# A change to a kernel

A Trainium2 kernel in Tile. Each change is traced through the code before it is run; then its result is given, and at the end why.

## The inputs

From the reference program:

~~~python
D_MODEL = 1024
BATCH = 1
SEQ = 1024
DEPTH = 1
GDN_HEADS = 4
GDN_HEAD_DIM = 128
GDN_WIDTH = GDN_HEADS * GDN_HEAD_DIM
GDN_CONV = 4
GDN_CHUNK = 64
DIL_HEADS = 8
DIL_HEAD_DIM = 64
DIL_WIDTH = DIL_HEADS * DIL_HEAD_DIM
DIL_PATTERNS = ((128, 1), (512, 4), (2048, 16))
BAND_BLOCK = 128
MIX_WIDTH = GDN_WIDTH + DIL_WIDTH
IN_COLS = 3 * GDN_WIDTH + GDN_WIDTH + 2 * GDN_HEADS + 3 * DIL_WIDTH
D_FF = 2816
FFN_CONV = 3
EPS = 1e-6
D_MIX = D_MODEL
D_A = D_MIX // 2
D_B = D_MIX - D_A
CHUNK = 128
H_A = 4
HD_A = D_A // H_A
H_B = 4
HD_B = D_B // H_B
CONV_W = 31
D_FF_2 = 4 * D_MODEL
IN_COLS_2 = 2 * D_A + 2 * D_B
_drawn_inputs = setup_inputs
def setup_inputs(seed=0):
    out = dict(first_inputs(seed))
    for name, value in second_inputs(seed + 1).items():
        if name != "x":
            out[name + "_2"] = value
    return out
def setup_inputs(seed=0):
    import zlib
    import numpy as np
    out = dict(_drawn_inputs(seed))
    spreads = {}
    factors = {'norm1_w': 3.159,
     'gdn_norm_w': 5.619,
     'norm2_w': 3.696,
     'sgu_ln_g_2': 4.012,
     'sgu_ln_b_2': 8.0,
     'conv_b_2': 3.793,
     'conv_ln_g_2': 2.751,
     'conv_ln_b_2': 7.267}
    for name, (base, spread) in spreads.items():
        noise = np.random.default_rng([zlib.crc32(name.encode()), seed]).standard_normal(out[name].shape)
        drawn = base * np.exp(spread * noise) if base else spread * noise
        out[name] = __import__('jax').numpy.asarray(drawn.astype(out[name].dtype))
    for name, factor in factors.items():
        out[name] = (out[name] * factor).astype(out[name].dtype)
    return out
~~~

## The kernel

This version passes the check below. Parts that the changes do not touch are left out, as marked.

~~~python
from collections import deque
from contextlib import ExitStack
import numpy as np
import concourse.bass as bass
import concourse.tile as tile
from concourse import mybir
from concourse._compat import with_exitstack
F32 = mybir.dt.float32
F32R = mybir.dt.float32r
BF16 = mybir.dt.bfloat16
AF = mybir.ActivationFunctionType
ALU = mybir.AluOpType
AX = mybir.AxisListType
P = 128
S = 1024
H = 512
D = 1024
NT = S // P
# ... lines 19 to 23 left out
NEG = -1.0e30
RWORDS = 28864
FWORDS = 20064
ROWS = [
# ... lines 28 to 32 left out
def shape_constants():
    i = np.arange(P)
    up = i[:, None] <= i[None, :]
    f = np.float32
    sq = [np.eye(P), up, np.repeat((i == P - 1)[:, None], P, 1)]
    for lv in range(7):
# ... lines 39 to 41 left out
        sq.append(-m.T.astype(f) if lv else m)
    diag = np.where(i[:, None] <= i[None, :], 0.0, NEG)
    prev = np.where(i[None, :] <= i[:, None], 0.0, NEG)
    back = i[None, :] - i[:, None]
    near = lambda lo, hi: (back >= lo) & (back <= hi)
    times = near(0, 64) * 1 + ((back >= 0) & (back % 2 == 0))
# ... lines 48 to 54 stand in the diff
    }
class Ev:
    def __init__(self):
        self.done, self.t = False, 0.0
    def set(self, t):
        self.done, self.t = True, t
def after(*evs):
    def cond():
        return max((e.t for e in evs), default=0.0) if all(e.done for e in evs) else -1.0
    return cond
class Task:
    def __init__(self, gen, prio, eng, t, seq):
        self.gen, self.prio, self.eng, self.t, self.seq = gen, prio, eng, t, seq
        self.cond = None
        self.done = Ev()
# ... lines 70 to 72 left out
class Weaver:
    LAT = {"PE": 200.0, "ACT": 140.0, "DVE": 130.0, "POOL": 80.0, "SP": 0.0}
# ... lines 75 to 81 left out
    STEP, SCP, WH = 2, 7, 7
    KP0, KP1, KP2, KP3 = 0, 0, 0, 3
    WIN, WINL, PW = 6000.0, 2500.0, 250.0
    def __init__(self):
        self.free = {k: 0.0 for k in self.LAT}
        self.tasks, self.seq = [], 0
        self.t, self.eng, self.end, self.hold = 0.0, None, None, False
    def spawn(self, gen, prio=5, eng="PE", t=None):
        self.seq += 1
        tk = Task(gen, prio, eng, self.ready() if t is None else t, self.seq)
        self.tasks.append(tk)
        return tk.done
    def ready(self, eng=None):
        if self.end is None:
            return self.t
        return self.end + self.LAT[self.eng] + (self.TOPE if eng == "PE" and self.eng in ("ACT", "DVE") else 0.0)
    def cost(self, eng, ns):
        if eng == "PE" and not self.warm:
            ns *= 2.0
        if self.eng is not None and eng != self.eng:
            self.t = max(self.t, self.ready(eng))
        start = max(self.free[eng], self.t)
        self.free[eng] = self.end = start + ns
        self.eng = eng
    def later(self, ns):
        self.t = self.ready() + ns
        self.eng, self.end = None, None
    def run(self):
        while self.tasks:
            now = self.free["PE"]
            best, key = None, None
            for tk in self.tasks:
# ... lines 114 to 119 left out
                st = max(t, self.free[tk.eng])
# ... lines 121 to 142 left out
class Ring:
    def __init__(self, slots):
        self.q = deque(slots)
    def get(self, eng):
        yield eng, lambda: self.q[0].t if self.q else -1.0
        return self.q.popleft()
    def put(self, slot, t):
        slot.t = t
        self.q.append(slot)
# ... lines 152 to 169 left out
        n, (_, b, x) = self.size(n), fit
# ... lines 171 to 194 left out
        self.hi, self.lo = (v3(b.ap, H) for b in bufs)
# ... lines 196 to 203 left out
def v3(ap, b):
    return ap.rearrange("p (a b) -> p a b", b=b)
class Prog(Weaver):
# ... lines 207 to 211 left out
    def dbg(self, name, ap, sl=None):
        if name in self.dump:
            self.nc.sync.dma_start(self.dump[name] if sl is None else self.dump[name][sl], ap)
    def mm(self, out, lhsT, rhs, start, stop, loose=False):
        n, m = cols(rhs), cols(lhsT)
        load = 112.0 if m > 64 else 56.0
        if rhs.dtype == F32:
            c = max(1.667 * n + 5.0, 2.0 * load)
        elif rhs.dtype == F32R:
            far = lhsT.ap[-1][0] > 1
            c = max(0.417 * n + 13.3, 240.0 if far else load)
        else:
            c = max(0.417 * n, 28.0)
        self.cost("PE", c)
        kw = {"skip_group_check": True} if loose else {}
        self.nc.tensor.matmul(out, lhsT, rhs, start=start, stop=stop, **kw)
# ... lines 228 to 238 left out
    def act(self, out, in_, func=AF.Copy, bias=None, scale=None, accum=None):
        kw = {}
        extra = 0.0
        if bias is not None:
            kw["bias"] = bias
            extra += 0.0 if isinstance(bias, float) else 93.0
        if scale is not None:
            kw["scale"] = scale
            extra += 0.0 if isinstance(scale, float) else 93.0
        if accum is not None:
            kw["accum_out"] = accum
            extra += 93.0
        self.cost("ACT", (52.0 if in_.space == bass.MemoryType.PSUM else 94.0) + 0.833 * cols(in_) + extra)
        self.nc.scalar.activation(out, in_, func, **kw)
    def tt(self, out, a, b, op):
        self.cost("DVE", 75.0 + 1.042 * cols(a))
        self.nc.vector.tensor_tensor(out, a, b, op)
    def ts(self, out, a, s1, op0, s2=None, op1=None):
        n = cols(a)
        self.cost("DVE", (189.0 + 0.521 * n) if n > 64 else (75.0 + 1.042 * n))
        if s2 is None:
            self.nc.vector.tensor_scalar(out, a, s1, None, op0)
        else:
            self.nc.vector.tensor_scalar(out, a, s1, s2, op0, op1)
    def stt(self, out, a, s, b, op0, op1):
        self.cost("DVE", 130.0 + 1.042 * cols(a))
        self.nc.vector.scalar_tensor_tensor(out, a, s, b, op0, op1)
    def vcopy(self, out, in_):
        self.cost("DVE", 75.0 + 1.042 * cols(in_))
        self.nc.vector.tensor_copy(out, in_)
    def ptt(self, out, a, b, op):
        self.cost("POOL", 75.0 + 2.25 * cols(a))
        self.nc.gpsimd.tensor_tensor(out, a, b, op)
    def dma(self, out, in_, nbytes=0):
        self.cost("SP", self.ISSUE)
# ... lines 274 to 279 stand in the diff
            t[0] += 1
        def go():
            fn()
            for t in toks:
                t[0] -= 1
            return
            yield
        return self.spawn(go(), prio, eng)
    def psum(self, name="ps"):
# ... lines 289 to 292 left out
        return self.ps.tile([P, H], F32, name="ps_" + name, tag="ps")
    def rstd(self, out, ss, scale):
        n = cols(ss)
        ms = self.sp.tile([P, 64], F32, name="ms", tag="ms")[:, :n]
        self.cost("POOL", 120.0 + 2.0 * n)
        self.nc.gpsimd.tensor_scalar(ms, ss, scale, EPS, ALU.mult, ALU.add)
        self.cost("POOL", 300.0 + 165.0 * n)
        self.nc.gpsimd.tensor_tensor(out, ms, self.nhalf.to_broadcast([P, n]), ALU.pow)
    def scal(self, name, n, bufs=4):
        return self.sp.tile([P, n], F32, name=name, tag="%s%d" % (name, n), bufs=bufs)
    def fring(self, n, words, kind="F"):
        b = [Buf(self.F if kind == "F" else self.R, words) for _ in range(n)]
# ... lines 305 to 309 left out
    def room(self, n, eng="SP", arena=None):
        arena = arena or self.F
        yield eng, lambda: 0.0 if arena.fits(n) else -1.0
        return Buf(arena, n)
# ... lines 314 to 317 left out
    def put(self, ring, slot):
        ring.put(slot, self.ready())
    def consts(self):
        nc, tc, a, ctx = self.nc, self.tc, self.a, self.ctx
        self.cp = cp = ctx.enter_context(tc.tile_pool(name="cst", bufs=1))
        self.ps = ctx.enter_context(tc.tile_pool(name="ps", bufs=8, space=bass.MemoryType.PSUM))
        self.sp = ctx.enter_context(tc.tile_pool(name="small", bufs=2))
        self.dr = ctx.enter_context(tc.tile_pool(name="dram", bufs=1, space=bass.MemoryType.DRAM))
# ... lines 326 to 337 left out
        self.band = cp.tile([P, 768], F32, name="band")
# ... lines 339 to 342 left out
    def consts2(self, ev):
        nc, a = self.nc, self.a
        nc.sync.dma_start(self.sqt[:, 1:10], a["c_sq"][:, P:10 * P].rearrange("p (m c) -> p m c", c=P))
        rows = sum(n for _, n in ROWS)
# ... lines 347 to 350 left out
        stg = yield from self.room(3 * P)
        st = v3(stg.ap, P)
        for g in range(3):
            top = min(P, rows - g * P)
            for name, n in ROWS:
                src = a[name]
                dims = " ".join("abcd"[:len(src.shape)])
                src = src.rearrange(dims + " -> (" + dims + ")").rearrange("(r c) -> r c", c=P)
                lo, hi = max(self.off[name], g * P), min(self.off[name] + n, (g + 1) * P)
                if lo < hi:
# ... lines 361 to 367 stand in the diff
            top = min(P, rows - g * P)
            pt = self.psum("prow")
            self.tp(pt[:, :top], st[:top, g, :])
            self.act(self.pcol[:, g * P:g * P + top], pt[:, :top])
        self.act(self.maskb, bs.ap)
        self.act(self.identb, self.ident)
        bs.give()
# ... lines 375 to 378 left out
    def wstream(self, srcs, raw, hl, out, prio=0):
        for src in srcs:
            rs = yield from raw.get("SP")
            k, n = src.shape[0] // P, src.shape[1]
            rt = v3(rs.ap[:, :k * n], n)
            self.dma(rt, src.rearrange("(k p) n -> p k n", p=P), k * P * n * 4)
            yield "ACT"
            hs = yield from hl.get("ACT")
            hi, lo = (v3(x[:, :k * n], n) for x in self.halves(hs.ap))
            self.act(hi, rt)
            yield "DVE"
            self.tt(lo, rt, hi.bitcast(F32), ALU.subtract)
            self.put(raw, rs)
            hs.hi, hs.lo = hi, lo
            hs.t = self.ready()
# ... lines 394 to 397 left out
    def stream(self, srcs, raw, hl, prio=0):
        q = deque()
        self.spawn(self.wstream(list(srcs), raw, hl, q), prio=prio, eng="SP", t=0.0)
# ... lines 401 to 403 left out
        for _ in range(n):
            ws.append((yield from self.pop(q)))
        return ws
    def pop(self, q, eng="PE"):
        yield eng, lambda: q[0].t if q else -1.0
        return q.popleft()
    def bcast(self, src):
        b = Buf(self.F, D)
        if len(src.shape) == 1:
            src = src.rearrange("(o d) -> o d", o=1)
# ... lines 414 to 424 left out
    def norm_tok(self, x, y, j, wb, dst, r=None, prio=None):
# ... lines 426 to 428 left out
        self.task.prio = prio or self.task.prio
# ... lines 430 to 452 left out
    def norm_half(self, evs, ys, yr, name, dst):
        yield "PE", after(*evs)
        for k in range(KD):
# ... lines 456 to 462 left out
            for q, s in enumerate(ys):
                self.tp(pt[:, q * P:(q + 1) * P], s.ap[:, k * P:(k + 1) * P])
            hi, lo = p.hi[:, k % 4], p.lo[:, k % 4]
            self.act(hi, pt, AF.Copy, scale=w)
            self.stt(lo, pt, w, hi.bitcast(F32), ALU.mult, ALU.subtract)
            if k < KD - 1:
                self.hold = True
# ... lines 470 to 472 left out
    def piece(self):
        return Piece([Buf(self.R, 4 * H) for _ in range(2)])
    def hbuf(self):
        return [self.piece() for _ in range(2)]
    def gemm_fm(self, ps, w, c0, h, ks=range(KD)):
# ... lines 478 to 480 left out
    def gemm_tm(self, ps, ws, h, j, n0=0, n1=H, ks=None):
        kk = [(w, q) for w in ws for q in range(w.hi.shape[1])]
        ts = slice(j * P, (j + 1) * P)
# ... lines 484 to 488 left out
    def in_steps(self, mms):
        for k, m in enumerate(mms):
            m()
            if (k + 1) % int(self.STEP) == 0:
                self.hold = True
                yield "PE"
    def proj1(self):
        a, nc = self.a, self.nc
        w_in = a["w_in"][0]
# ... lines 498 to 504 stand in the diff
        srcs = [w_in[:, c:c + 256] for c in range(0, 1536, 256)]
        srcs += [w_in[k * 512:(k + 1) * 512, 1536:2056] for k in range(2)]
        srcs += [w_in[:, c:c + 256] for c in (2056, 2568, 2312, 2824, 3080, 3336)]
        xr = self.fring(8, D)
        hT = [self.hbuf() for _ in range(2)]
        hev = []
        wb = None
        for hf in range(2):
            evs = []
            for j in range(4):
                s = yield from xr.get("SP")
                i = 4 * hf + j
                self.dma(s.ap, a["x"][0, i * P:(i + 1) * P, :], 524288)
                e = Ev()
                e.set(self.ready())
# ... lines 520 to 523 left out
                self.hold = True
# ... lines 525 to 527 left out
        self.spawn(self.drain(xr, 8), prio=4, eng="SP")
        rawr, accr, vsr = (Ring([]) for _ in range(3))
        def rings():
            for r, n, w in ((rawr, 3, 1028), (accr, 2, S), (vsr, 2, S)):
                yield from self.more(r, n, w)
# ... lines 533 to 537 left out
        self.spawn(rings(), prio=4, eng="SP", t=0.0)
        self.spawn(rest(), prio=4, eng="SP", t=self.ready())
        posts, drains = [], []
        first = True
        for part in range(3):
            for blk in range(2):
# ... lines 544 to 547 left out
                got = {}
                for mm, hf in ((0, 0), (1, 0), (0, 1), (1, 1)) if first else ((0, 0), (0, 1), (1, 0), (1, 1)):
# ... lines 550 to 553 left out
                    h, rs = blk * 2 + mm, got[mm]
# ... lines 555 to 564 left out
                first = False
                self.put(hl, w)
        drains += [self.spawn(self.drain(r, n, evs=list(posts)), prio=4, eng="SP") for r, n in ((rawr, 3), (accr, 2), (vsr, 2))]
        zev = Ev()
        self.scalars = self.spawn(self.gdn_scalars(list(posts), zev), prio=3, eng="SP")
        ws = yield from self.pops(q, 2)
        for i in range(NT):
            for n0 in (0, 260):
                ps = self.psum("z")
                self.gemm_tm(ps, ws, hT[i // 4], i % 4, n0, n0 + 260)
                s = yield from st.get("PE")
                def out(s=s, ps=ps, n0=n0, i=i):
                    n = min(260, 512 - n0)
                    self.act(s.ap[:, :n], ps[:, :n], AF.Silu)
                    if n0:
                        self.act(self.ab[:, i], ps[:, 252:260])
                    self.dma(self.zd[i * P:(i + 1) * P, n0:n0 + n], s.ap[:, :n])
                    self.put(st, s)
                e = self.evac("ACT", out)
                self.hold = True
# ... lines 585 to 587 left out
        self.spawn(self.tell(zev, [e]), prio=3, eng="SP")
        drains.append(self.spawn(self.drain(raw, 1), prio=4, eng="SP"))
        self.spawn(self.drain(hl, 2), prio=4, eng="SP")
        self.gdnev = self.spawn(self.gdn(drains), prio=int(self.GP), eng="PE")
        for blk in range(2):
            posts = []
            self.task.prio = int((self.QP0, self.QP1)[blk])
            for part in range(2):
                w = yield from self.pop(q)
                for mm in range(2):
                    m = blk * 2 + mm
                    for hf in range(2):
                        ps = self.psum("dil")
                        yield from self.in_steps([lambda k=k: self.gemm_fm(ps, w, mm * P, hT[hf], (k,)) for k in range(KD)])
# ... lines 602 to 616 stand in the diff
            self.spawn(self.tell(self.qkev[blk], list(posts)), prio=4, eng="SP")
        posts = []
        self.task.prio = int(self.VP)
        for n0 in (0, 256):
            w = yield from self.pop(q)
            for i in range(NT):
                ps = self.psum("dv")
                yield from self.in_steps([lambda k=k: self.gemm_tm(ps, [w], hT[i // 4], i % 4, 0, 256, ks=(k,)) for k in range(KD)])
                s = yield from st.get("PE")
                def out(s=s, ps=ps, i=i, n0=n0):
                    self.act(s.ap[:, :256], ps[:, :256])
                    self.dma(self.vd[i * P:(i + 1) * P, n0:n0 + 256], s.ap[:, :256])
                    self.put(st, s)
                posts.append(self.evac("ACT", out))
                self.hold = True
# ... lines 632 to 636 left out
        for r, n in ((raw, 1), (hl, 1), (st, 2)):
            self.spawn(self.drain(r, n), prio=4, eng="SP")
        self.spawn(self.tell(self.vev, posts), prio=4, eng="SP")
        self.task.prio = 8
    @staticmethod
    def tell(ev, evs):
        yield "SP", after(*evs)
        ev.set(max(e.t for e in evs))
    def norm1(self, s, xr, junk, j, wb, dst, ev, prio):
        yield "ACT", ev
        r = yield from self.rms(s.ap, junk.ap)
        yield from self.norm_tok(s.ap, s.ap, j, wb, dst, r, prio)
        self.put(xr, s)
    def conv4(self, part, h, rs, rawr, accr, vsr, e):
        yield "DVE", after(e)
        m = part * 4 + h
# ... lines 653 to 664 left out
        dst = (self.qf, self.kf, self.vf)[part]
# ... lines 666 to 677 left out
    def gdn_scalars(self, evs, zev):
# ... lines 679 to 684 left out
        rs = tb.ap[:, 9 * NC4:9 * NC4 + 64].rearrange("p (h c) -> p h c", c=NT)
# ... lines 686 to 703 left out
        beta, xa, e, s, s2, acc, g, gc, gl, ngc = (col(n) for n in ("beta", "xa", "e", "s", "s2", "acc", "g", "gc", "gl", "ngc"))
# ... lines 705 to 757 left out
    def gdn_intra(self, c, t):
        gs = self.gs
        K, Q, V, X, KEM, AT, LT, U, T, GKM = t
        E = KEM
        HH = range(GH)
        for dst, src in ((K, self.kf), (Q, self.qf), (V, self.vf)):
# ... lines 764 to 840 left out
        if c:
            pw = self.ps4("w")
# ... lines 843 to 846 left out
    def gdn(self, drains):
# ... lines 848 to 852 left out
        for sl in free.q:
            sl.ap = [v3(sl.buf.ap[:, j * 512:(j + 1) * 512], P) for j in range(10)]
        self.spawn(self.opiece(0, 0), prio=4, eng="SP")
# ... lines 856 to 867 left out
        self.spawn(feed(), prio=3, eng="SP")
# ... lines 869 to 871 left out
        for c in range(NT):
            yield "PE", after(done[c])
            Q, AT, KEM, WT, U, V = self.intra[c]
# ... lines 875 to 911 left out
    def gdn_out(self, c, po, o, og, z, zr):
# ... lines 913 to 917 left out
        self.cost("DVE", 600.0)
        self.nc.vector.tensor_reduce(so, osq, AX.X, ALU.add)
        self.tt(so, so, gs["sqs2"][:, c], ALU.mult)
# ... lines 921 to 923 left out
        for h in range(GH):
            self.stt(ob[:, h], po[:, h], ro[:, h:h + 1], zz[:, h], ALU.mult, ALU.mult)
# ... lines 926 to 931 left out
        hi, lo = (x[:, :, (c % 4) * P:(c % 4 + 1) * P] for x in self.oT[c // 4][0])
        w = self.par("gdn_norm_w", 0)
        self.act(hi, pt, AF.Copy, scale=w)
        self.stt(lo, pt, w, hi.bitcast(F32), ALU.mult, ALU.subtract)
    def opiece(self, hf, n):
        bufs = []
        for _ in range(2):
            bufs.append((yield from self.room(4 * H, arena=self.R)))
        self.op[hf][n] = p = Piece(bufs)
        self.oT[hf][n] = p.hi, p.lo
    def dil(self):
        nc = self.nc
        self.rd = self.dr.tile([8, S], F32, name="rd")
        self.md = self.dr.tile([8, 16 * P], F32, name="md")
        self.mf = [self.dr.tile([8, S], F32, name="mf%d" % x) for x in range(2)]
        sta, mov = Ring([]), Ring([])
        sta.bufs, mov.bufs = [], []
        yield "SP", after(self.gmem)
        mb = yield from self.room(2 * P)
# ... lines 951 to 957 stand in the diff
            s = Slot(b.ap)
            s.buf = b
            self.spawn(self.dil_aug(s, ring, ring is mov), prio=4, eng="ACT")
        def memory():
            yield from unit(mov)
            yield from unit(sta)
            yield from self.opiece(1, 0)
            for r in (sta, mov, sta, sta):
                yield from unit(r)
            for hf in range(2):
                yield from self.opiece(hf, 1)
        self.spawn(memory(), prio=4, eng="SP")
# ... lines 970 to 978 stand in the diff
                yield "SP"
            yield "SP", after(*maxs)
            mb.give()
        self.spawn(scan(), prio=9, eng="SP")
        vr, ptr, stage, recr = (Ring([]) for _ in range(4))
        def fill():
            for r, n, w in ((vr, 2, 1536), (ptr, int(self.PTR), H), (stage, 2, S), (recr, 1, S), (vr, 2, 1536), (self.wraw, 2, D)):
                yield from self.more(r, n, w)
            self.filled.set(0.0)
        self.spawn(fill(), prio=4, eng="SP")
        V = {}
        def loadv(pr):
            for pat in (0, 1):
                s = yield from vr.get("SP")
                vt = v3(s.ap, 192)
                self.cost("POOL", 500.0)
                nc.gpsimd.memset(vt[:, :, 64:128], 1.0)
                for hh in range(2):
                    src = self.vd[:, (2 * pr + hh) * 64:(2 * pr + hh + 1) * 64]
                    o = vt[:, :, hh * 128:hh * 128 + 64]
                    if pat == 0:
                        self.dma(o, src.rearrange("(b j) c -> j b c", j=P), 262144)
                    else:
                        self.dma(o, src.rearrange("(m x) c -> m x c", x=8), 262144)
                e = Ev()
                e.set(self.ready())
                V[pr, pat] = (vt, s, e)
                self.hold = True
                yield "SP"
        def allv():
            yield "SP", after(self.vev)
            for pr in range(4):
                yield from loadv(pr)
            yield from self.drain(vr, 4)
# ... lines 1013 to 1028 stand in the diff
        fins, last = [], []
        for pr in range(4):
            den, ob = [], {}
            for hh in (1, 0):
                h = 2 * pr + hh
                yield "SP", after(self.vev)
                last = [self.spawn(self.dil_pv(pr, hh, box, here[h], bb.ap, V, vr, ptr, stage, ob, mov, sta), prio=5, eng="PE")]
                den += last
                self.hold = True
                yield "SP"
            fins.append(self.spawn(self.dil_fin(pr, ob, den, stage, recr), prio=4, eng="SP"))
        yield "SP", after(*last)
        bb.give()
        for r, n in ((sta, 2), (mov, 1), (ptr, int(self.PTR))):
            yield from self.drain(r, n)
        yield "SP", after(*fins)
        for r, n in ((stage, 2), (recr, 1)):
            yield from self.drain(r, n)
    def drain(self, ring, n, eng="SP", evs=()):
        yield eng, after(*evs)
        for _ in range(n):
            s = yield from ring.get(eng)
            s.buf.give()
    def more(self, ring, n, words, arena=None):
        if not hasattr(ring, "bufs"):
            ring.bufs = []
        for _ in range(n):
            b = yield from self.room(words, arena=arena)
            ring.bufs.append(b)
            s = Slot(b.ap)
# ... lines 1059 to 1099 stand in the diff
                    j = junk[:, o:o + n]
                    w = band[:, 256 + o:512 + o] if c >= 8 else band[:, 256 - n:256]
                    self.cost("DVE", 80.0 + 1.042 * n)
                    nc.vector.tensor_tensor_reduce(j, ps[:, o:o + n], w, 1.0, -3.0e38, ALU.add, ALU.max, mt[:, c:c + 1])
            evs.append(self.evac("DVE", go, prio=int(self.SCANP)))
        if h > self.SCANO:
            yield "PE", after(self.gdone[h - 1 - int(self.SCANO)])
        for g in range(4):
# ... lines 1108 to 1110 left out
            for b in (2 * g, 2 * g + 1):
                kw, n = slice(max(b - 1, 0) * P, (b + 1) * P), 256 if b else 128
                scores(ps[:, o:o + n], q.ap, slice(b * P, (b + 1) * P), lambda t: t[:, kw])
                todo.append((o, n, b))
# ... lines 1115 to 1130 stand in the diff
        self.put(sta, q)
        self.put(mov, k)
        yield "PE", after(*evs)
        pt = self.psum("mt")
        self.tp(pt[0:16, 0:P], mt)
# ... lines 1136 to 1150 stand in the diff
        self.act(s.ap[64:128, S:2 * S], flat(slice(64, 128)), AF.Copy, scale=0.0)
        for r in () if moving else (64, 96):
            yield "ACT"
            self.act(s.ap[r:r + 1, S:2 * S], flat(slice(r, r + 1)), AF.Identity, bias=1.0, scale=0.0)
        self.put(ring, s)
# ... lines 1156 to 1168 stand in the diff
        yield "PE", after(e)
        kn, kr, q = box.pop(h)
        QA, QB = (q.ap[:, j * S:(j + 1) * S] for j in range(2))
        def back(ring, s):
            if h == int(self.WH):
# ... lines 1174 to 1176 left out
        loaded = lambda pat: lambda: V[pr, pat][2].t if (pr, pat) in V else -1.0
        second = not hh
        vs = [slice(0, 128), slice(64, 192)][hh]
        O = [self.psum("O"), self.psum("O")]
        def scores(o, t, kw, qw):
            self.mm(o, t[:, kw], qw(QA), True, False, True)
            self.mm(o, t[0:97, S + kw.start:S + kw.stop], qw(QB[0:97]), False, True, True)
        work = [(0, g) for g in range(4)] + [(1, g) for g in range(4)]
        pend, begun = deque(), set()
        def pv(s, out, v, p):
            self.mm(out, v, p, s not in begun, True, True)
            begun.add(s)
        def emit_s(pat, g):
            sl = yield from ptr.get("PE")
            ps = self.psum("T")
            n = 384 if pat == 0 and g == 3 else 512
            for x in range(2):
                b = 2 * g + x
                if pat == 0:
                    qw = slice(b * P, min((b + 2) * P, S))
                    scores(ps[:, 256 * x:256 * x + qw.stop - qw.start], kn.ap, slice(b * P, (b + 1) * P), lambda t: t[:, qw])
                else:
                    r = g + 4 * x
                    scores(ps[:, 256 * x:256 * x + 256], kr.ap, slice(r * P, (r + 1) * P), lambda t: self.eights(t, g))
            if g == 3:
                back(sta, kr if pat else kn)
                if pat:
                    back(mov, q)
                elif h == int(self.WH):
                    self.spawn(self.weights(2), prio=4, eng="SP")
            def band():
                d = sl.ap[:, :n]
                if pat:
                    self.tt(d, ps, mk[:, 256:768], ALU.add)
                elif n == 512:
                    m = mk[:, 0:256].rearrange("p (o c) -> p o c", o=1).to_broadcast([P, 2, 256])
                    self.tt(v3(d, 256), v3(ps, 256), m, ALU.add)
                else:
                    self.tt(d[:, 0:256], ps[:, 0:256], mk[:, 0:256], ALU.add)
                    self.tt(d[:, 256:n], ps[:, 256:n], mk[:, 0:P], ALU.add)
                self.act(d, d, AF.Exp)
            return sl, self.evac("DVE", band)
        def emit_pv(pat, g, sl):
            vt = V[pr, pat][0]
            for x in range(2):
# ... lines 1222 to 1230 stand in the diff
                    pv(g // 2, out, vt[:, g + 4 * x, vs], v3(sl.ap[:, 256 * x:256 * x + 256], P))
            self.put(ptr, sl)
        LA = int(self.LA)
        for it in work[:LA]:
            pend.append((it, (yield from emit_s(*it))))
            self.hold = True
            yield "PE"
        for it in work[LA:] + [None] * LA:
            (pat, g), (sl, ev) = pend.popleft()
            if not g:
                self.hold = True
                yield "PE", loaded(pat)
            yield "PE", after(ev)
            emit_pv(pat, g, sl)
            if second and g == 3:
                self.put(vr, V[pr, pat][1])
            if it is not None:
                pend.append((it, (yield from emit_s(*it))))
            self.hold = True
            yield "PE"
        st = yield from stage.get("PE")
        to = st.ap.rearrange("p (a s x) -> p s a x", a=2, s=2)
        self.act(to[:, 0], v3(O[0], 256))
        self.vcopy(to[:, 1], v3(O[1], 256))
# ... lines 1255 to 1270 stand in the diff
            self.tt(rs.ap[w], ob[hh].ap[w], rs.ap[w], ALU.mult)
        for st in ob.values():
            self.put(stage, st)
        yield "ACT"
        for hf in range(2):
            hi, lo = (x[:, pr, :].rearrange("p (l r) -> p l r", r=8) for x in self.oT[hf][1])
            src = rs.ap.rearrange("p (r l) -> p l r", r=8)[:, 64 * hf:64 * hf + 64, :]
            self.act(hi, src)
            self.tt(lo, src, hi.bitcast(F32), ALU.subtract)
        self.put(recr, rs)
    def sources(self):
        a = self.a
        def out(w):
            return [w[r:r + 256, n:n + H] for b in (0, H) for n in (0, H) for r in (b, b + 256)]
# ... lines 1285 to 1313 left out
        for _ in range(n):
            yield from self.grow()
    def grow(self, eng="SP"):
# ... lines 1317 to 1324 left out
        for hf in range(2):
# ... lines 1326 to 1339 left out
        for hf in range(2):
# ... lines 1341 to 1373 left out
        self.hold = True
    def ffn(self, x, h, hev, nf, np_, up, mid, tail, last):
        G = {}
        self.gT = Ring([self.unit() for _ in range(2)])
        def tile(i, last_, todo):
            kk = [(g, w) for ws, gs in todo for g, w in zip(gs, ws)]
            ts = slice(i * P, (i + 1) * P)
            for n in (0, H):
                ps = self.psum("dn")
                for q, (g, w) in enumerate(kk):
                    self.mm3(ps, g.hi[:, ts], g.lo[:, ts], w.hi[:, 0, n:n + H], w.lo[:, 0, n:n + H], q == 0, q == len(kk) - 1)
                e = self.evac("DVE", lambda xs=x[i][:, n:n + H], ps=ps: self.tt(xs, xs, ps, ALU.add))
                if n and last_:
                    last(i, after(e))
                self.hold = True
                yield "PE"
# ... lines 1390 to 1417 left out
        first = 2 // np_
        ws = yield from self.pops(self.wq, 2)
        for hf in range(2):
# ... lines 1421 to 1467 left out
    def split(self, g, src, lo=0, hi=S, hf=None):
# ... lines 1469 to 1489 left out
        self.spawn(fill(), prio=4, eng="SP")
        self.spawn(units(), prio=4, eng="SP")
# ... lines 1492 to 1497 left out
        def conv3(f, evs, g, hf=None):
# ... lines 1499 to 1584 left out
    def sgu_setup(self):
        a, nc = self.a, self.nc
        got = []
        for _ in range(4):
# ... lines 1589 to 1620 left out
        for lo, hi in cuts:
# ... lines 1622 to 1661 left out
        self.act(y, pb, AF.Silu, scale=self.par("conv_ln_g_2", m), bias=self.par("conv_ln_b_2", m))
        yield "ACT", after(self.lnev)
        hi, lo = (t[:, m] for t in self.oT[hf][1])
# ... lines 1665 to 1679 left out
        self.spawn(self.more(sig, 2, H), prio=4, eng="SP")
        self.cdone = [[Ev() for _ in range(4)] for _ in range(2)]
        W = {}
        for m, hf in ((0, 0), (1, 0), (0, 1), (1, 1), (2, 0), (2, 1), (3, 0), (3, 1)):
# ... lines 1684 to 1714 left out
    def block2(self, h, hev):
# ... lines 1716 to 1718 left out
        for _ in range(8):
# ... lines 1720 to 1724 left out
        self.spawn(self.more(tmp, 1, H), prio=4, eng="SP")
# ... lines 1726 to 1775 left out
        for hf in range(2):
# ... lines 1777 to 1791 left out
        for hf in range(2):
            self.op[hf][1] = self.piece()
            self.oT[hf][1] = (self.op[hf][1].hi, self.op[hf][1].lo)
        for _ in range(2):
# ... lines 1796 to 1808 left out
        for hf in range(2):
            self.spawn(reload(hf), prio=4, eng="SP")
        def ready(ab, hf):
            return after(*self.cdone[hf]) if ab else after(*sev[hf])
        yr = Ring([])
        def more():
            yield "SP", lambda: 0.0 if len(xb) == NT else -1.0
            yield from self.more(yr, 6, D)
        self.spawn(more(), prio=4, eng="SP")
# ... lines 1818 to 1820 left out
        self.spawn(self.drain(yr, 3, evs=hev4[1]), prio=4, eng="SP")
        fw = self.bcast(a["final_g_2"])
        sqr = Ring([])
        self.spawn(self.more(sqr, 2, S), prio=4, eng="SP")
# ... lines 1825 to 1865 left out
        p.spawn(p.main(), prio=8, eng="SP")
# ... lines 1867 to 1892 left out
~~~

## The check

Each version is built for the chip and then run in the instruction-level simulator with its race detector on. The run must end, and the outputs must be finite and agree with the reference within bounds. A version can fail by a data race, a semaphore race, a deadlock, NaN or inf, wrong values, a read of memory that it has not written, or a refusal by the build. The simulator fills memory that was never written with NaN and refuses most reads of bytes that still belong to an earlier tile. Tile gives a tile its slot at its first write; tiles of one tag take their slots in the order in which the code first writes them, while other ready work may be reordered; a deadlock over slots is found when the kernel is built.

## Change 1, to the kernel above

~~~diff
--- before.py
+++ after.py
@@ -48,7 +48,9 @@
     own = np.where(times > 0, np.log(np.maximum(times, 1)), NEG)
     fore, aft = (np.where(near(*x), 0.0, NEG) for x in ((1, 64), (0, 63)))
     top = np.minimum(own, 0.0)
-    band = np.concatenate([prev.T, diag.T, top.T, fore.T, aft.T, top.T, diag, prev, own, aft, fore, own], 1)
+    turn = i.reshape(16, 8).T.reshape(-1)
+    band = np.concatenate([prev.T[turn], diag.T[turn], top.T, fore.T, aft.T, top.T,
+                           diag[:, turn], prev[:, turn], own, aft, fore, own, diag], 1)
     return {
         "c_sq": np.concatenate([x.astype(f) for x in sq], 1),
         "c_band": band.astype(f),
@@ -274,6 +276,10 @@
         self.nc.sync.dma_start(out, in_)
         self.dmaq = max(self.dmaq, self.end + 650.0) + nbytes / 360.0
         self.end = self.dmaq + 900.0
+    def dma2(self, out, in_, nbytes=0):
+        self.cost("POOL", 800.0)
+        self.dq.dma_start(out, in_)
+        self.end += 1500.0 + nbytes / 200.0
     def evac(self, eng, fn, k=1, prio=1):
         toks = list(self.psq)[-k:]
         for t in toks:
@@ -361,7 +367,7 @@
                     self.dma(st[lo - g * P:hi - g * P, g, :], src[lo - self.off[name]:hi - self.off[name], :])
         self.hold = True
         bs = yield from self.room(P)
-        self.dma(bs.ap, a["c_band"][:, 768:896], 65536)
+        self.dma(bs.ap, a["c_band"][:, 1536:1664], 65536)
         self.dma(self.band, a["c_band"][:, 0:768], 393216)
         yield "PE", ev
         for g in range(3):
@@ -498,7 +504,9 @@
         d = lambda name, r, c: self.dr.tile([r, c], F32, name=name)
         self.qf, self.kf, self.vf = d("qf", 512, S), d("kf", 512, S), d("vf", 512, S)
         self.zd, self.vd = d("zd", S, 512), d("vd", S, 512)
-        self.qk = [[d(n + p, 512, S) for p in ("h", "l")] for n in ("q", "k")]
+        self.qs = self.dr.tile([8, P, S], F32, name="qs")
+        self.kh = [self.dr.tile([8, P, S], F32, name="kh%d" % x) for x in range(2)]
+        self.kl = [d("kl%d" % x, 512, S) for x in range(2)]
         self.ab = self.cp.tile([P, NT, 8], F32, name="ab")
         self.ssq = self.cp.tile([P, 8, NT], F32, name="ssq")
         raw, hl, st = self.fring(2, 2080), self.fring(3, 4160, "R"), self.fring(2, 1040)
@@ -602,15 +610,44 @@
                         s = yield from st.get("PE")
                         def out(s=s, ps=ps, part=part, m=m, hf=hf):
                             hi, lo = (s.ap[:, x * H:(x + 1) * H].bitcast(F32R) for x in range(2))
-                            self.act(hi, ps, AF.Copy, scale=(0.125, 1.0)[part])
-                            if part:
-                                self.tt(lo, ps, hi.bitcast(F32), ALU.subtract)
+                            eights = lambda t: t.rearrange("p (b m r) -> p b r m", r=8, m=16)
+                            rows = lambda t: t.rearrange("p (b r m) -> p b r m", r=8, m=16)
+                            c = slice(hf * H, hf * H + H)
+                            if not part:
+                                self.act(rows(hi), eights(ps))
+                                self.tt(rows(lo), eights(ps), rows(hi.bitcast(F32)), ALU.subtract)
+                                for x in range(4):
+                                    w = slice(x // 2 * 64, x // 2 * 64 + 64)
+                                    o = x % 2
+                                    self.dma(self.qs[2 * m + x // 2, o * 64:o * 64 + 64, c], s.ap[w, o * H:o * H + H], 131072)
                             else:
+                                self.act(hi, ps, AF.Copy, scale=0.125)
                                 self.stt(lo, ps, 0.125, hi.bitcast(F32), ALU.mult, ALU.subtract)
-                            for x, dst in enumerate(self.qk[part]):
-                                self.dma(dst[m * P:(m + 1) * P, hf * H:(hf + 1) * H], s.ap[:, x * H:(x + 1) * H], 262144)
+                                for x in range(4):
+                                    w = slice(x // 2 * 64, x // 2 * 64 + 64)
+                                    o = x % 2
+                                    self.dma(self.kh[0][2 * m + x // 2, o * 64:o * 64 + 64, c], s.ap[w, 0:H], 131072)
+                                self.dma(self.kl[0][m * P:(m + 1) * P, c], s.ap[:, H:2 * H], 262144)
                             self.put(st, s)
-                        posts.append(self.evac("ACT", out))
+                        def turned(s, ps=ps, m=m, hf=hf):
+                            hi, lo = (s.ap[:, x * H:(x + 1) * H].bitcast(F32R) for x in range(2))
+                            eights = lambda t: t.rearrange("p (m r) -> p r m", r=8)
+                            rows = lambda t: t.rearrange("p (r m) -> p r m", r=8)
+                            part = lambda t: t.rearrange("p (r m) -> p r m", r=8)[:, :, hf * 64:hf * 64 + 64]
+                            self.act(rows(hi), eights(ps), AF.Copy, scale=0.125)
+                            self.stt(rows(lo), eights(ps), 0.125, rows(hi.bitcast(F32)), ALU.mult, ALU.subtract)
+                            for x in range(4):
+                                w = slice(x // 2 * 64, x // 2 * 64 + 64)
+                                o = x % 2
+                                self.dma(part(self.kh[1][2 * m + x // 2, o * 64:o * 64 + 64, :]), rows(s.ap[w, 0:H]), 131072)
+                            self.dma(part(self.kl[1][m * P:(m + 1) * P, :]), rows(s.ap[:, H:2 * H]), 262144)
+                            self.put(st, s)
+                        s2 = (yield from st.get("PE")) if part else None
+                        def both(out=out, turned=turned, s2=s2):
+                            out()
+                            if s2:
+                                turned(s2)
+                        posts.append(self.evac("ACT", both))
                         self.hold = True
                         yield "PE"
                 self.put(hl, w)
@@ -951,7 +988,9 @@
         M = v3(mb.ap, P)
         bb = yield from self.room(768)
         self.dma(bb.ap, self.a["c_band"][:, 768:1536], 393216)
-        scans, maxs, got = [[], []], [Ev(), Ev()], Ev()
+        scans, maxs = [[], []], [Ev(), Ev()]
+        mine = [Ev() for _ in range(8)]
+        self.dq = self.nc.gpsimd
         def unit(ring):
             b = yield from self.room(2 * S, arena=self.R)
             ring.bufs.append(b)
@@ -970,9 +1009,10 @@
         def scan():
             for n, h in enumerate(range(8)):
                 yield "SP", after(self.qkev[h // 4])
+                q = yield from sta.get("SP")
                 k = yield from mov.get("SP")
-                q = yield from sta.get("SP")
-                scans[h // 4].append(self.spawn(self.dil_scan(h, k, q, mov, sta, M, got if h == 7 else None), prio=int(self.SCP), eng="SP"))
+                scans[h // 4].append(self.spawn(self.dil_scan(h, k, q, mov, sta, M, mine[h]), prio=int(self.SCP), eng="SP"))
+                yield "SP", after(mine[h])
                 if n % 4 == 3:
                     self.spawn(self.dil_max(M, h // 4, after(*scans[h // 4]), maxs[h // 4]), prio=6, eng="DVE")
                 self.hold = True
@@ -1013,16 +1053,18 @@
         self.spawn(allv(), prio=6, eng="SP")
         box, here = {}, [Ev() for _ in range(8)]
         def load():
-            yield "SP", after(got)
+            yield "SP", after(mine[7])
             for h in (1, 0, 3, 2, 5, 4, 7, 6):
                 box[h] = []
                 for r in (sta, sta, mov):
                     box[h].append((yield from r.get("SP")))
                 kn, kr, q = box[h]
                 self.dil_fetch(1, h, kn)
-                e = self.spawn(self.dil_turn(kn, lambda kr=kr: kr), prio=4, eng="ACT")
                 self.dil_fetch(0, h, q)
-                self.spawn(self.dil_rows(h, q, after(e, maxs[h // 4]), here[h]), prio=4, eng="SP")
+                self.dil_fetch(2, h, kr)
+                e = Ev()
+                e.set(self.ready())
+                self.spawn(self.dil_rows(h, q, after(e, maxs[h // 4]), here[h]), prio=4, eng="POOL")
                 self.hold = True
                 yield "SP"
         self.spawn(load(), prio=4, eng="SP")
@@ -1059,41 +1101,49 @@
             s.buf = b
             self.put(ring, s)
     def dil_fetch(self, x, h, s):
-        r = slice(h * 64, h * 64 + 64)
-        hi, lo = (d[r, :] for d in self.qk[x])
         A, B = (s.ap[:, j * S:(j + 1) * S].bitcast(F32) for j in range(2))
-        for o, i in ((A[0:64], hi), (A[64:128], (lo, hi)[x]), (B[0:64], (hi, lo)[x])):
-            self.dma(o, i, 262144)
+        hi = (self.qs, *self.kh)[x][h]
+        lo = self.kl[x - 1][h * 64:h * 64 + 64, :] if x else hi[0:64]
+        self.dma(A, hi, 524288)
+        self.dma(B[0:64], lo, 524288)
     def dil_turn(self, a, other):
         yield "ACT", lambda: 0.0 if other() else -1.0
         b = other()
-        turn = lambda t: t.rearrange("p (m r) -> p r m", r=8)
         for o, n in ((0, P), (S, 64)):
-            self.act(v3(b.ap[:n, o:o + S], P), turn(a.ap[:n, o:o + S].bitcast(F32)))
+            src = a.ap[:n, o:o + S].bitcast(F32).rearrange("p (b r m) -> p r b m", r=8, m=16)
+            self.act(b.ap[:n, o:o + S].rearrange("p (r b m) -> p r b m", r=8, m=16), src)
     def dil_rows(self, h, q, cond, done):
-        yield "SP", cond
+        yield "POOL", cond
         for r, d in zip((64, 96), self.mf):
-            self.dma(q.ap[r:r + 1, S:2 * S].bitcast(F32), d[h:h + 1, :])
+            self.dma2(q.ap[r:r + 1, S:2 * S].bitcast(F32), d[h:h + 1, :])
         done.set(self.ready())
-    def dil_scan(self, h, k, q, mov, sta, M, got):
+    def dil_scan(self, h, k, q, mov, sta, M, mine):
         nc = self.nc
         self.dil_fetch(0, h, q)
+        landed = self.ready()
+        self.hold = True
+        yield "SP"
         self.dil_fetch(1, h, k)
-        landed = self.ready()
-        KA, KB = (k.ap[:, j * S:(j + 1) * S] for j in range(2))
-        other = []
+        first = Ev()
+        first.set(self.ready())
+        self.hold = True
+        yield "SP"
+        other, more = [], []
+        turn = self.spawn(self.dil_turn(q, lambda: other and other[0]), prio=4, eng="ACT", t=landed)
         def room():
-            other.append((yield from sta.get("ACT")))
-            if got:
-                got.set(self.ready())
-        turn = self.spawn(self.dil_turn(q, lambda: other and other[0]), prio=4, eng="ACT", t=landed)
-        self.spawn(room(), prio=4, eng="ACT", t=0.0)
+            other.append((yield from sta.get("SP")))
+            k = yield from mov.get("SP")
+            self.dil_fetch(2, h, k)
+            more.append(k)
+            mine.set(self.t)
+        second = self.spawn(room(), prio=4, eng="SP", t=0.0)
+        yield "PE", after(first)
         band, junk = self.band, self.djunk
         mt = self.scal("mt", 16, 3)
         evs = []
         def scores(o, t, qw, kw):
-            self.mm(o, t[:, qw], kw(KA), True, False)
-            self.mm(o, t[0:97, S + qw.start:S + qw.stop], kw(KB[0:97]), False, True)
+            self.mm(o, t[:, qw], kw(k.ap[:, 0:S]), True, False)
+            self.mm(o, t[0:97, S + qw.start:S + qw.stop], kw(k.ap[0:97, S:2 * S]), False, True)
         def top(ps, todo):
             def go():
                 for o, n, c in todo:
@@ -1115,16 +1165,18 @@
                 o += n
             top(ps, todo)
             self.hold = True
-        yield "PE", after(turn)
+        self.put(mov, k)
+        yield "PE", after(turn, second)
         self.put(sta, q)
-        q = other[0]
+        q, k = other[0], more[0]
         self.hold = True
+        pair = lambda t, g: t.rearrange("p (a g m) -> p g a m", a=2, g=4)[:, g]
         for g in range(4):
             yield "PE", after(*evs[-2:-1])
             ps = self.psum("S8")
             for x in range(2):
                 r = g + 4 * x
-                scores(ps[:, x * 256:x * 256 + 256], q.ap, slice(r * P, (r + 1) * P), lambda t: self.eights(t, g))
+                scores(ps[:, x * 256:x * 256 + 256], q.ap, slice(r * P, (r + 1) * P), lambda t: pair(t, g))
             top(ps, [(x * 256, 256, 8 + g + 4 * x) for x in range(2)])
             if g < 3:
                 self.hold = True
@@ -1136,15 +1188,16 @@
         yield "ACT"
         t = self.sp.tile([16, P], F32, name="mtt", tag="mtt", bufs=1)
         self.act(t, pt[0:16, 0:P])
-        self.dma(self.md[h:h + 1, :].rearrange("o (x j) -> (o x) j", j=P), t)
-        yield "SP"
+        yield "POOL"
+        self.dma2(self.md[h:h + 1, :].rearrange("o (x j) -> (o x) j", j=P), t)
+        yield "POOL"
         b = slice(8 * h, 8 * h + 8)
         src = self.md[h].rearrange("(x j) -> x j", j=P)
-        self.dma(M[b, 0, :], src[0:8])
-        self.dma(M[b, 1, :].rearrange("b (x m) -> b x m", m=16), src[8:16].rearrange("x (b m) -> b x m", m=16))
+        self.dma2(M[b, 0, :], src[0:8])
+        self.dma2(M[b, 1, :].rearrange("b (x m) -> b x m", m=16), src[8:16].rearrange("x (b m) -> b x m", m=16))
     @staticmethod
     def eights(t, g):
-        return t.rearrange("p (m a g) -> p g a m", a=2, g=4)[:, g]
+        return t.rearrange("p (b a g m) -> p g a b m", a=2, g=4, m=16)[:, g]
     def dil_aug(self, s, ring, moving):
         flat = lambda a: self.sqt[a, 2:10].rearrange("p a b -> p (a b)")
         yield "ACT"
@@ -1156,13 +1209,13 @@
     def dil_max(self, M, g, ev, done):
         yield "DVE", ev
         n = slice(32 * g, 32 * g + 32)
-        a8 = M[n, 0, :].rearrange("p (m x) -> p x m", x=8)
-        self.tt(a8, a8, M[n, 1, :].rearrange("p (x m) -> p x m", m=16), ALU.max)
+        self.tt(M[n, 0, :], M[n, 0, :], M[n, 1, :], ALU.max)
         hi, lo = (M[n, x, :].bitcast(F32R) for x in (1, 0))
         self.act(hi, M[n, 0, :], AF.Copy, scale=-1.0)
         self.stt(lo, M[n, 0, :], -1.0, M[n, 1, :], ALU.mult, ALU.subtract)
+        yield "POOL"
         for x, d in enumerate(self.mf):
-            self.dma(d.rearrange("h (b j) -> (h b) j", j=P)[n], M[n, 1 - x, :])
+            self.dma2(d.rearrange("h (b j) -> (h b) j", j=P)[n], M[n, 1 - x, :])
         done.set(self.ready())
     def dil_pv(self, pr, hh, box, e, mk, V, vr, ptr, stage, ob, mov, sta):
         h = 2 * pr + hh
@@ -1222,9 +1275,9 @@
                 if pat == 0:
                     b = 2 * g + x
                     n = 256 if b < 7 else 128
-                    pw = sl.ap[:, 256 * x:256 * x + n].rearrange("p (l a s b) -> p s l a b", a=2, s=2, b=2)
+                    pw = sl.ap[:, 256 * x:256 * x + n].rearrange("p (q s c l) -> p s q c l", s=2, c=2, l=16)
                     for s in range(2):
-                        out = O[s].rearrange("p (a b l) -> p l a b", a=2, b=2)[:, 16 * b:16 * b + n // 8]
+                        out = O[s].rearrange("p (e h l) -> p h e l", e=4, l=16)[:, b:b + n // P]
                         pv(s, out, vt[:, b, vs], pw[:, s])
                 else:
                     out = O[g // 2].rearrange("p (a b l) -> p b a l", a=2, b=2)[:, g % 2]
@@ -1255,16 +1308,18 @@
         ob[hh] = st
         row = 64 if hh == 0 else 0
         dt = self.scal("den", 8)
-        self.dma(dt, st.ap[row:row + 1, :].rearrange("o (p j) -> o p j", j=8))
+        yield "POOL"
+        self.dma2(dt, st.ap[row:row + 1, :].rearrange("o (p j) -> o p j", j=8))
         yield "DVE"
         self.cost("DVE", 150.0)
         self.nc.vector.reciprocal(dt, dt)
-        self.dma(self.rd[h:h + 1, :].rearrange("o (p j) -> (o p) j", j=8), dt)
+        yield "POOL"
+        self.dma2(self.rd[h:h + 1, :].rearrange("o (p j) -> (o p) j", j=8), dt)
     def dil_fin(self, pr, ob, den, stage, recr):
-        yield "SP", after(*den)
-        rs = yield from recr.get("SP")
+        yield "POOL", after(*den)
+        rs = yield from recr.get("POOL")
         for hh in range(2):
-            self.dma(rs.ap[64 * hh:64 * hh + 64, :], self.rd[2 * pr + hh:2 * pr + hh + 1, :].to_broadcast([64, S]), 262144)
+            self.dma2(rs.ap[64 * hh:64 * hh + 64, :], self.rd[2 * pr + hh:2 * pr + hh + 1, :].to_broadcast([64, S]), 262144)
         yield "DVE"
         for hh in range(2):
             w = slice(64 * hh, 64 * hh + 64)
~~~

### Trace

1. Hunks in order.
 - `shape_constants`: `turn` permutes four band blocks; `c_band` goes from 12 to 13 blocks of 128 (1664 columns).
 - `dma2`: DMA issued by `self.dq`, costed on POOL.
 - `consts2`: `bs` reads 1536:1664.
 - `proj1`: DRAM `qk` becomes `qs`, `kh[0..1]` [8,128,1024] and `kl[0..1]` [512,1024].
 - Evacuation: the 0.125 moves from q to k, q is permuted, and `turned` takes a second `st` slot.
 - `dil`, `scan`, `load`: `got` becomes `mine[h]`; `kr` is fetched.
 - `dil_fetch`, `dil_turn`, `dil_rows`, `dil_scan`: new sources, and a second `mov` slot per head.
 - `md`, `M`, `eights`, `dil_max`: new index order, POOL DMAs.
 - `emit_pv`, the `dil_pv` tail, `dil_fin`: new views, POOL DMAs.

2. Permutation. `turn = i.reshape(16, 8).T.reshape(-1)` gives turn[r*16+m] = m*8+r. The write `rows(hi)` "p (b r m)" from `eights(ps)` "p (b m r) -> p b r m" puts token b*128+8m+r at b*128+16r+m. For hf=0, token 9 (m=1, r=1) lands at 17, and turn[17]=9. In the scan, queries are rows, so `prev.T[turn]` and `diag.T[turn]` are permuted by row. In `dil_pv`, queries are columns, so `diag[:, turn]` and `prev[:, turn]` fit. Keys stay natural. The natural `diag` for `maskb` sits in block 12, columns 1536:1664, which `bs` reads. The declaration of `c_band` on the kernel side is left out.

3. Are the new evacuation operands legal? `self.tt(rows(lo), eights(ps), rows(hi.bitcast(F32)), ALU.subtract)` has shape [128,4,8,16], three free dims, one PSUM input and one SBUF input. VectorE may take one tensor input from PSUM, and the PSUM read is fp32. An operand's partition is separate from its element steps, per the Trainium skill's SBUF page, so three element dims fit a 3-D pattern. `turned` has two free dims.

4. Contents of the DRAM tensors. For m=0, x=0..3: head 0 rows 0:64 from `s.ap[0:64, 0:512]` (hi), rows 64:128 from columns 512:1024 (lo), then head 1 from partitions 64:128. So `qs` = [hi; lo]. For `kh[0]` both halves read `s.ap[w, 0:H]`, giving [hi; hi], and `kl[0]` is lo. `dil_fetch(0)` gives A=[hi;lo], B=`hi[0:64]`; x=1 or 2 gives A=[hi;hi], B=lo. The sum is hi·hi + lo·hi + hi·lo, as before. The scale 0.125 still appears exactly once, on k. Last trip m=3, x=3: head 7, rows 64:128. All bytes are written.

5. `kh[1]`: `rows(hi)` (8 r, 64 m) goes to `[:, :, hf*64:hf*64+64]` of (8 r, 128 m), both sides [64,8,64]. hf=0 and 1 fill l 0:128. Its reads wait on `self.qkev[...]`, told after `posts`; `both` issues the DMAs of `out` and `turned` in one task, so writers precede readers in code and Tile tracks the DRAM tiles.

6. Can the two-slot `st` ring lock? With part=1 one trip holds both slots. The preceding evacuation is its own task, spawned before, and its `out`/`turned` put the slots back without needing the current trip. Trip k=0 of part 1 waits at most for part 0's last `put(st, s)`. The slots have 1040 words, and 1024 are used. No circular wait arises.

7. `mov` and `sta`, two and four units by `memory`. Head 0: q=sta1, k=mov1, then `room` takes sta2 and mov2 and sets `mine[0]`. Head 1: q=sta3, then k needs head 0's `self.put(mov, k)`, reached after pattern 0 without waiting on `second`. Head 1's `room` takes mov from head 0's end or from its own first `put`. Even if only mov1 exists when head 0 begins, its `put(mov, k)` feeds its own `room`. Only one requester asks at a time, since `scan` waits on `mine[h]`, and `load` waits on `mine[7]`, set after head 7 holds everything. Reversed get order is harmless for the same reason.

8. Does late binding of `k` in `scores` pick the wrong slot? Matmuls are issued immediately in `self.mm`; the delayed `go` uses only `ps` and `mt`. `room` has its own local `k`. `q, k = other[0], more[0]` comes after `after(turn, second)`. The second fetch into a reused buffer is written after the earlier matmuls in code, so Tile orders that overwrite.

9. Pattern 1 of the scan. `dil_turn` maps (b r m) to (r b m), so row l=b*16+m of residue r is natural. `pair(t, g)` on (a g m) takes residues g and g+4, matching the old order. Stationary slots come from `sta` with ones in rows 64 and 96; moving rows are zero, so the product there is 0. `other` carries the same ones from `dil_aug`.

10. Maxima. `M[b,0]` rows are blocks in position order 16r+m; `M[b,1]` is written as (x m), x=r. So `self.tt(M[n, 0, :], M[n, 0, :], M[n, 1, :], ALU.max)` aligns directly, and `mf` is in q's position order, as `dil_rows` copies it.

11. `dil_pv` views. `eights` "p (b a g m)" [:, g] yields a, b, m, so the columns are a*128+l, as masks `mk[:, 256:768]` expect. For pattern 0, n=256: "(q s c l)" gives q=4 (block, r bit 2), s=bit 1, c=bit 0, l=m. The output "(e h l) -> p h e l" sliced b:b+2 is [2,4,16], e=(bit 2, bit 0). The moving side is [4,2,16]: is that mismatch refused? Existing `scores` writes a flat 256-column output from a (2,128) moving view, and flattening here gives (block, a, c, l) on both sides. For b=7, n=128: [1,4,16] against [2,2,16]. Pattern 1 uses O[g//2], (a, g%2, l): the same addresses. First-touch columns per b are the old set, 16b to 16b+n/8 in four strips, so accumulation bits behave as before.

12. POOL DMAs. Every `dma2` pair is fp32 to fp32 between SBUF and DRAM, without transpose; a plain copy is legal from GpSimd, per the Trainium skill's DMA page. No PSUM operand appears: `t` is the SBUF copy of `pt`. `self.dq` is set in `dil` before any spawn that uses it. Dependences remain tracked: the `md` write precedes its reads in one task, `mf` reads wait on `maxs`, and `rd` reads wait on `den`. `self.dmaq` is only a cost. `mb.give()` waits on `maxs`, set after the `mf` DMAs are issued.

13. Stationary `kr` in `load`: `dil_fetch(2, h, kr)` fills A and B[0:64]; rows 64:97 hold the `dil_aug` values. Event `e` replaces the ACT turn, and the data order comes from Tile. Small tags: `mt` (3), `mtt` (1) and `den` (4) see no more first writes than before; `mtt` and `den` each have their reader in the same task, and `mt`, written in the delayed `go` tasks, is read in `dil_scan` after `yield "PE", after(*evs)`. SBUF sums are unchanged, as new storage is DRAM only.

14. Weighing. No fault was met. The riskiest new access is the pattern 0 output view in `emit_pv`, closed by "p (e h l) -> p h e l" agreeing with "(q s c l)" in flattened order; next is the `mov` ring, closed by `self.put(mov, k)` before the wait on `second`. What remains is the left-out width of `c_band` and the builder's treatment of the new views. The forecast is a pass.

Verdict before the run: it passes the check (chance of passing: 82 in 100).

### Result

The version passed the check.

## Why change 1 passed

A near version produced NaN or inf:

~~~text
NonfiniteError: dt.float32@ps_gcb_1820_set:[[512, 128], [1, 128]]_acted has 36 nonfinite elements, 0.2197265625%
~~~

From that version to this one:

~~~diff
--- before.py
+++ after.py
@@ -51,5 +51,5 @@
     turn = i.reshape(16, 8).T.reshape(-1)
     band = np.concatenate([prev.T[turn], diag.T[turn], top.T, fore.T, aft.T, top.T,
-                           diag[:, turn], prev[:, turn], own, aft, fore, own], 1)
+                           diag[:, turn], prev[:, turn], own, aft, fore, own, diag], 1)
     return {
         "c_sq": np.concatenate([x.astype(f) for x in sq], 1),
@@ -368,5 +368,5 @@
         self.hold = True
         bs = yield from self.room(P)
-        self.dma(bs.ap, a["c_band"][:, 768:896], 65536)
+        self.dma(bs.ap, a["c_band"][:, 1536:1664], 65536)
         self.dma(self.band, a["c_band"][:, 0:768], 393216)
         yield "PE", ev
~~~

The place easiest to break is a second reader of the band table. The change permutes block 6 to `diag[:, turn]`, at columns 768:896, for the permuted queries of the dilated part. Until then, `bs` read that same block to build `maskb` through `self.act(self.maskb, bs.ap)`, a mask that needs natural column order. The passing version appends a natural `diag` as block 12 and reads it with `self.dma(bs.ap, a["c_band"][:, 1536:1664], 65536)`.

The near version lacks exactly those two edits, so its `maskb` has shuffled columns. `diag` is 0 where row <= column and NEG elsewhere. With `turn[1] = 8`, column 1 leaves rows 0 to 8 unmasked, while rows 2 to 8 should be masked. The message reports 36 nonfinite elements in `ps_gcb_1820` after an activation, which is 36 of the 16384 in a 128 by 128 region. Likely, unmasked positive decay exponents overflow there; the lines that use `maskb` are left out.

The rule comes from the code: a constant block with two readers cannot be permuted for one alone. The message confirms the nonfinite values but does not name the mask.

On a chip. No chip run of this version is shown, and a pass in the simulator leaves that open.

The trace in hindsight. One clause of step 12 is false: not every `dma2` pair runs between SBUF and DRAM, because in the `dil_pv` tail `self.dma2(dt, st.ap[row:row+1, :].rearrange("o (p j) -> o p j", j=8))` copies from a `stage` slot to the `den` tile, both in SBUF. It is still a plain fp32 copy, so the step's conclusion stands. Step 8 is loose as well: `go` also uses `band` and `junk`, though not `k`. Step 2 decided it: it places "The natural `diag` for `maskb`" in block 12, columns 1536:1664, and that recounts correctly (12 × 128 = 1536, 13 blocks make 1664). Step 14 ranks the `emit_pv` view as riskiest instead, whereas the near version shows the mask block is where a small omission fails. The pass settles, in the simulator, the left-out width of `c_band`, the builder's acceptance of the views in step 11, and the ring order of steps 6 and 7. Step 2 rested on left-out lines for the `c_band` declaration.

To carry over. When a change reorders a block of a shared constant table, list every slice that reads that block, by column range, and check that each reader outside the change still gets the order it needs.
